# A change to a kernel

A Trainium2 kernel in Tile. Each change is traced through the code before it is run; then its result is given, and at the end why.

## The inputs

From the reference program:

~~~python
D_MODEL = 2048
BATCH = 1
SEQ = 512
DEPTH = 1
PLE_DIM = 256
ATTN_WIDTH = D_MODEL // 2
CONV_WIDTH = D_MODEL - ATTN_WIDTH
HEAD_DIM = 64
N_Q_HEADS = ATTN_WIDTH // HEAD_DIM
N_KV_HEADS = 4
GQA_GROUP = N_Q_HEADS // N_KV_HEADS
KV_WIDTH = N_KV_HEADS * HEAD_DIM
WINDOW = 128
BLOCK = 128
ROT_DIM = HEAD_DIM // 4
ROPE_THETA = 500000.0
CONV_K = 3
CONV_GROUPS = 16
EPS = 1e-6
NEG_INF = -1e30
SEG_WIDTHS = (ATTN_WIDTH, KV_WIDTH, KV_WIDTH, ATTN_WIDTH,
              CONV_WIDTH, CONV_WIDTH, CONV_WIDTH, CONV_WIDTH)
IN_WIDTH = sum(SEG_WIDTHS)
SPLITS = [int(v) for v in np.cumsum(SEG_WIDTHS)[:-1]]
kernel_name = "hymba_swa_sink_shortconv_ple"
_drawn_inputs = setup_inputs
def setup_inputs(seed: int = 0) -> dict:
    key = jax.random.key(seed)
    ks = jax.random.split(key, 16)
    f32 = jnp.float32
    nrm = lambda k, shape, scale: jax.random.normal(k, shape, f32) * scale
    return {
        "x": nrm(ks[0], (BATCH, SEQ, D_MODEL), 1.0),
        "p": nrm(ks[1], (DEPTH, BATCH, SEQ, PLE_DIM), 1.0),
        "norm_gain": 1.0 + nrm(ks[2], (DEPTH, D_MODEL), 0.02),
        "w_in": nrm(ks[3], (DEPTH, D_MODEL, IN_WIDTH), D_MODEL ** -0.5),
        "q_norm_gain": 1.0 + nrm(ks[4], (DEPTH, HEAD_DIM), 0.02),
        "k_norm_gain": 1.0 + nrm(ks[5], (DEPTH, HEAD_DIM), 0.02),
        "attn_sinks": nrm(ks[6], (DEPTH, N_Q_HEADS), 0.5),
        "conv_w": nrm(ks[7], (DEPTH, CONV_K, CONV_WIDTH), CONV_K ** -0.5),
        "w_out": nrm(ks[8], (DEPTH, D_MODEL, D_MODEL), D_MODEL ** -0.5),
        "ple_gate_norm_gain": 1.0 + nrm(ks[9], (DEPTH, D_MODEL), 0.02),
        "w_ple_gate": nrm(ks[10], (DEPTH, D_MODEL, D_MODEL), D_MODEL ** -0.5),
        "b_ple_gate": nrm(ks[11], (DEPTH, D_MODEL), 0.01),
        "w_ple_proj": nrm(ks[12], (DEPTH, PLE_DIM, D_MODEL), PLE_DIM ** -0.5),
        "ple_norm_gain": 1.0 + nrm(ks[13], (DEPTH, D_MODEL), 0.02),
    }
def setup_inputs(seed=0):
    import zlib
    import numpy as np
    out = dict(_drawn_inputs(seed))
    spreads = {}
    factors = {'norm_gain': 3.79,
     'q_norm_gain': 180.33,
     'k_norm_gain': 154.707,
     'attn_sinks': 200.0,
     'ple_gate_norm_gain': 200.0,
     'b_ple_gate': 200.0,
     'ple_norm_gain': 200.0}
    for name, (base, spread) in spreads.items():
        noise = np.random.default_rng([zlib.crc32(name.encode()), seed]).standard_normal(out[name].shape)
        drawn = base * np.exp(spread * noise) if base else spread * noise
        out[name] = __import__('jax').numpy.asarray(drawn.astype(out[name].dtype))
    for name, factor in factors.items():
        out[name] = (out[name] * factor).astype(out[name].dtype)
    return out
~~~

## The kernel

This version passes the check below. Parts that the changes do not touch are left out, as marked.

~~~python
from contextlib import ExitStack
import numpy as np
import concourse.bass as bass
import concourse.tile as tile
from concourse import mybir
from concourse._compat import with_exitstack
F32 = mybir.dt.float32
F32R = mybir.dt.float32r
AF = mybir.ActivationFunctionType
ALU = mybir.AluOpType
P = 128
T = 512
D = 2048
KT = D // P
NB = T // P
HD = 64
NH = 16
NKV = 4
ROT = 16
EPS = 1e-6
NEG = -1e30
TQ, TK, TV, TGA, TCB, TCC, TCH, TGC = 0, 8, 10, 12, 20, 28, 36, 44
NIN = 52
def f32(ap):
    return ap.bitcast(F32)
@with_exitstack
def hymba_layer(ctx: ExitStack, tc: tile.TileContext, io):
    nc = tc.nc
    PSUM = bass.MemoryType.PSUM
    ctx.enter_context(tc.manual_schedule(engines={mybir.EngineType.PE}))
    const = ctx.enter_context(tc.tile_pool(name="const", bufs=1))
    dram = ctx.enter_context(tc.tile_pool(name="dram", bufs=1, space=bass.MemoryType.DRAM))
    small = ctx.enter_context(tc.tile_pool(name="small", bufs=4))
    rowp = ctx.enter_context(tc.tile_pool(name="rowp", bufs=4))
    big = ctx.enter_context(tc.tile_pool(name="big", bufs=31))
    ps_t = ctx.enter_context(tc.tile_pool(name="ps_t", bufs=2, space=PSUM))
    wide = ctx.enter_context(ExitStack())
    wsp = wide.enter_context(tc.tile_pool(name="wsp", bufs=4, side="right"))
    wraw = wide.enter_context(tc.tile_pool(name="wraw", bufs=3, side="right"))
    hsp = wide.enter_context(tc.tile_pool(name="hsp", bufs=32, side="right"))
    ps_s = wide.enter_context(tc.tile_pool(name="ps_s", bufs=1, space=PSUM))
    ps_o = wide.enter_context(tc.tile_pool(name="ps_o", bufs=1, space=PSUM))
    ps_m = wide.enter_context(tc.tile_pool(name="ps_m", bufs=1, space=PSUM))
    ps_g_stack = ctx.enter_context(ExitStack())
    ps_g = ps_g_stack.enter_context(tc.tile_pool(name="ps_g", bufs=2, space=PSUM, side="right"))
    def cload(name, shape):
        t = const.tile(shape, F32, name=name)
        nc.gpsimd.dma_start(t, io[name])
        return t
    order = [TQ + i for i in range(8)]
# ... lines 51 to 53 left out
    E_AT = (0, 2, 4, 6)
# ... lines 55 to 62 left out
    RAW_AHEAD, SPLIT_AHEAD = 2, 3
    xt = []
    def load_x():
        xt.append(big.tile([P, T], F32, tag="big", name="x"))
        nc.sync.dma_start(xt[-1], io["x"][len(xt) - 1])
    def fetch(s):
        for j in range(min(s // 2 + RAW_AHEAD + 1, len(jobs))):
            if j not in raws:
                raws[j] = wraw.tile([P, 8, P], F32, name="raw")
                if j < 8:
                    for c in (slice(0, 4), slice(4, 8)):
                        load_x()
                        nc.sync.dma_start(raws[j][:, c], jobs[j][:, c])
                else:
                    nc.sync.dma_start(raws[j], jobs[j])
    def want(s, ahead):
        fetch(s)
        ahead = ahead if s > 5 else 0
        for j in range(min(s + ahead + 1, 2 * len(jobs))):
            if j not in splits:
                raw = raws[j // 2][:, (j % 2) * 4 : (j % 2) * 4 + 4]
                wh = wsp.tile([P, 4, P], F32R, name="wh")
                wl = wsp.tile([P, 4, P], F32R, name="wl")
                nc.scalar.copy(wh, raw)
                nc.vector.tensor_tensor(wl, raw, f32(wh), op=ALU.subtract)
                splits[j] = (wh, wl)
        return splits[s]
    def split_tile(src, scale=None, name="s", pool=None):
        pool, tag = (big, "big") if pool is None else (pool, "h")
        h = pool.tile([P, T], F32R, tag=tag, name=name + "h")
        l = pool.tile([P, T], F32R, tag=tag, name=name + "l")
        if scale is None:
            nc.scalar.copy(h, src)
            nc.vector.tensor_tensor(l, src, f32(h), op=ALU.subtract)
        else:
            nc.scalar.activation(h, src, AF.Copy, scale=scale)
            nc.vector.scalar_tensor_tensor(l, src, scale, f32(h), op0=ALU.mult, op1=ALU.subtract)
        return h, l
    later = []
    clock = [0]
    def at(when, fn):
        later.append((when, len(later), fn))
    def tick():
        clock[0] += 1
        for item in sorted(x for x in later if x[0] <= clock[0]):
            later.remove(item)
            item[2]()
    def flush():
        while later:
            tick()
    def mm3(ps, wh, wl, ah, al, first, last):
        nc.tensor.matmul(ps, wh, ah, start=first, stop=False)
        nc.tensor.matmul(ps, wh, al, start=False, stop=False)
        nc.tensor.matmul(ps, wl, ah, start=False, stop=last)
    job = [0]
    def next_job(ahead=SPLIT_AHEAD):
        job[0] += 1
        return want(job[0] - 1, ahead)
    def gemm_tile(acts, mid=None):
        ps = ps_g.tile([P, T], F32, name="psg")
        for k in range(KT):
            if k == KT // 2 and mid:
                mid()
            if k % 4 == 0:
                wh, wl = next_job()
            ah, al = acts[k]
            mm3(ps, wh[:, k % 4, :], wl[:, k % 4, :], ah, al, k == 0, k == KT - 1)
            if k % 2:
                tick()
        return ps
    const.tile([P, 8], F32, name="pad")
    half_neg = const.tile([P, 32], F32, name="half_neg")
    nc.vector.memset(half_neg, -0.5)
    zeros = big.tile([P, P], F32, tag="big", name="zeros")
    nc.vector.memset(zeros, 0.0)
    nc.scalar.activation(half_neg[:, 31:], zeros[:, :1], AF.Copy, bias=-0.5)
    warm_ps = ps_o.tile([P, P], F32, name="pso")
    for _ in range(10):
        nc.tensor.matmul(warm_ps, zeros, zeros, start=True, stop=True)
    ind = const.tile([P, 2 * P], F32R, name="ind")
    for c in range(2):
        nc.vector.tensor_copy(ind[:, c * P : (c + 1) * P], zeros)
    norm_g = const.tile([P, KT], F32, name="norm_gain")
    nc.sync.dma_start(norm_g, io["norm_gain"])
    ident = cload("ident", [P, P])
    gate_g = cload("ple_gate_norm_gain", [P, KT])
# ... lines 149 to 151 left out
    nsink = const.tile([P, NH], F32, name="nsink")
    def half_sums(pm, hl, t, first, last):
        w = ind[:, P - 2 * t : 2 * P - 2 * t]
        nc.tensor.matmul(pm, w, hl[0], start=first, stop=False)
        nc.tensor.matmul(pm, w, hl[1], start=False, stop=last)
    def take_rows(pm, rows):
        sb = big.tile([rows, T], F32, tag="big", name="rowsum")
        nc.scalar.copy(sb, pm[:rows])
        return sb
    def to_tokens(sb):
        rows = sb.shape[0]
        pt = ps_m.tile([P, T], F32, name="psm")
        out = pt[:, : NB * rows].rearrange("p (b r) -> p b r", r=rows)
        for b in range(NB):
            nc.tensor.transpose(out[:, b, :], sb[:, b * P : (b + 1) * P], ident[:rows, :rows])
        return out
    def rstd(ms, n, out):
        nc.vector.tensor_scalar(ms, ms, 1.0 / n, EPS, op0=ALU.mult, op1=ALU.add)
        width = int(np.prod(ms.shape[1:]))
        e = half_neg[:, :width]
        if len(ms.shape) == 3:
            e = e.rearrange("p (a b) -> p a b", a=ms.shape[1])
        nc.gpsimd.tensor_tensor(out, ms, e, op=ALU.pow)
    tok = {}
    def token_rstd(name, sq, out, when):
        def sums():
            pm = ps_o.tile([P, T], F32, name="pso")
            half_sums(pm, hl, 0, True, True)
            tok["s"] = take_rows(pm, 2)
        def turn():
            ms = small.tile([P, NB], F32, name="ms")
            nc.vector.tensor_reduce(ms, to_tokens(tok["s"]), axis=mybir.AxisListType.X, op=ALU.add)
            r = tok[name] = const.tile([P, NB], F32, name="r_" + name)
            rstd(ms, D, r)
            tok["rb"] = big.tile([P, NB, P], F32, tag="big", name="rb")
            nc.vector.tensor_copy(tok["rb"], r.unsqueeze(2).broadcast_to([P, NB, P]))
        def rows():
            pb = ps_m.tile([P, T], F32, name="psm")
            for b in range(NB):
                nc.tensor.transpose(pb[:, b * P : (b + 1) * P], tok["rb"][:, b, :], ident)
            nc.scalar.copy(out, pb)
# ... lines 193 to 195 left out
    acc = rowp.tile([P, T], F32, tag="rows", name="acc_x")
    hs = []
    head = ExitStack()
    head.enter_context(tc.manual_schedule(engines={mybir.EngineType.Activation, mybir.EngineType.DVE}))
    k_ps = ps_s.tile([P, 4, 2 * P], F32, name="pss").rearrange("p (t a) b -> p t (a b)", t=2)
    kv_ps = [k_ps[:, 0], k_ps[:, 1]] + [ps_t.tile([P, T], F32, name="pst") for _ in range(2)]
    for k in range(KT):
# ... lines 203 to 214 left out
        else:
            sq = big.tile([P, T], F32, tag="big", name="sq_x")
# ... lines 217 to 222 left out
    rx = rowp.tile([P, T], F32, tag="rows", name="rows_x")
    rx2 = rowp.tile([P, T], F32, tag="rows", name="rows_xx")
    rx2_tok = const.tile([P, NB], F32, name="rx2_tok")
    def x_squared():
        nc.vector.tensor_tensor(rx2_tok, tok["x"], tok["x"], op=ALU.mult)
        nc.vector.tensor_tensor(rx2, rx, rx, op=ALU.mult)
# ... lines 229 to 231 left out
    mixraw = [None] * 16
    with ExitStack() as att:
        tab = att.enter_context(tc.tile_pool(name="tab", bufs=1))
        ap = att.enter_context(tc.tile_pool(name="ap", bufs=2))
        cw = att.enter_context(tc.tile_pool(name="cw", bufs=2))
        mask = tab.tile([P, 2 * P], F32, name="mask")
        nc.gpsimd.dma_start(mask, io["mask"])
        cos = tab.tile([P, T], F32, name="cos")
        sin = tab.tile([P, T], F32, name="sin")
# ... lines 241 to 244 left out
        vv = tab.tile([P, NB, NKV, 2, HD], F32R, name="vv")
        nscale = tab.tile([P, NB, NH], F32, name="nscale")
        def squares(ps):
            sq = big.tile([P, T], F32, tag="big", name="sqh")
            nc.scalar.activation(sq, ps, AF.Square)
            return sq
        def head_scale(rows, out):
            shape = [P, NB, rows.shape[0]]
            ms = small.tile(shape, F32, name="msh")
            nc.vector.tensor_tensor(
                ms, to_tokens(rows), rx2_tok.unsqueeze(2).broadcast_to(shape), op=ALU.mult
            )
            rstd(ms, HD, ms)
            nc.vector.tensor_tensor(out, ms, tok["x"].unsqueeze(2).broadcast_to(shape), op=ALU.mult)
        def rotate(ps, g):
            t1 = big.tile([P, T], F32, tag="big", name="rot")
            sh = cw.tile([P, T], F32, tag="cw", name="shf", bufs=4)
            nc.vector.stream_shuffle(sh, ps, shuf)
            nc.vector.scalar_tensor_tensor(t1, ps, g[:, 0:1], cos, op0=ALU.mult, op1=ALU.mult)
            nc.vector.scalar_tensor_tensor(sh, sh, g[:, 1:2], sin, op0=ALU.mult, op1=ALU.mult)
            nc.vector.tensor_tensor(t1, t1, sh, op=ALU.add)
            return t1
# ... lines 267 to 269 left out
        rk = small.tile([P, NB, NKV], F32, name="rk")
        rbs = []
        def sum_k():
            pm = ps_o.tile([P, T], F32, name="pso")
            for t in range(2):
                half_sums(pm, sqs[t], t, t == 0, t == 1)
            tok["k"] = take_rows(pm, 4)
        def scale_k():
            head_scale(tok["k"], rk)
            for t in range(2):
                r = rk[:, :, 2 * t : 2 * t + 2]
                rbs.append(big.tile([P, NB, 2, HD], F32, tag="big", name="rkb"))
                nc.vector.tensor_copy(rbs[t], r.unsqueeze(3).broadcast_to([P, NB, 2, HD]))
        def finish_k(t):
            pb = ps_m.tile([P, T], F32, name="psm")
# ... lines 285 to 288 left out
            for hf in range(2):
                j = 2 * t + hf
                own, oth = slice(hf * HD, hf * HD + HD), slice((1 - hf) * HD, (1 - hf) * HD + HD)
                khh[j] = big.tile([P, T], F32R, tag="big", name="khh")
                kll[j] = big.tile([P, T], F32R, tag="big", name="kll")
# ... lines 294 to 301 left out
        for t in range(2):
            def scale_v(t=t):
                vt = tok["v", t] = big.tile([P, T], F32, tag="big", name="vt")
                nc.vector.tensor_tensor(vt, kv_ps[2 + t], rx, op=ALU.mult)
            def finish_v(t=t):
                vt = tok["v", t]
                pb = ps_m.tile([P, T], F32, name="psm")
                for b in range(NB):
                    nc.tensor.transpose(pb[:, b * P : (b + 1) * P], vt[:, b * P : (b + 1) * P], ident)
                src = pb.rearrange("p (b j d) -> p b j d", b=NB, j=2)
                hi, lo = vv[:, :, 2 * t : 2 * t + 2, 0, :], vv[:, :, 2 * t : 2 * t + 2, 1, :]
                nc.scalar.copy(hi, src)
                nc.vector.tensor_tensor(lo, src, f32(hi), op=ALU.subtract)
# ... lines 315 to 317 left out
        def q_tile(t):
            ps = gemm_tile(hs)
            sq = split_tile(squares(ps))
            def sum_q():
                if t % 4 == 0:
                    tok["q"] = ps_o.tile([P, T], F32, name="pso")
                half_sums(tok["q"], sq, t % 4, t % 4 == 0, t % 4 == 3)
                if t % 4 == 3:
                    tok["q"] = take_rows(tok["q"], 8)
            def scale_q():
                sl = nscale[:, :, 2 * t - 6 : 2 * t + 2]
                head_scale(tok["q"], sl)
                nc.vector.tensor_scalar(sl, sl, -(HD**-0.5), None, op0=ALU.mult)
# ... lines 331 to 334 left out
            for hf in range(2):
                own, oth = slice(hf * HD, hf * HD + HD), slice((1 - hf) * HD, (1 - hf) * HD + HD)
                st = big.tile([P, T], F32R, tag="big", name="qst")
# ... lines 338 to 340 left out
        def attention(j, n, when):
            lo = 0 if n else P
            cell = {}
            def scores():
                sc = ps_s.tile([P, 4, 2 * P], F32, name="pss")
# ... lines 346 to 350 left out
                t = ap.tile([P, 4, 2 * P], F32, name="prob")
                negm = small.tile([P, 4], F32, name="negm")
                sums = small.tile([P, 4], F32, name="sums")
                sk = small.tile([P, 4], F32, name="sk")
# ... lines 355 to 372 left out
            def turn():
                cell["pt"] = []
                for kt in range(lo // P, 2):
                    pt_ = ps_t.tile([P, T], F32, name="pst")
                    for r in range(4):
                        nc.tensor.transpose(
                            pt_[:, r * P : (r + 1) * P], cell["t"][:, r, kt * P : (kt + 1) * P], ident
                        )
                    h = ap.tile([P, T], F32R, name="pth_a", bufs=2)
                    l = ap.tile([P, T], F32R, name="ptl_a", bufs=2)
                    nc.scalar.copy(h, pt_)
                    nc.vector.tensor_tensor(l, pt_, f32(h), op=ALU.subtract)
                    cell["pt"].append((n - 1 + kt, h, l))
            def values():
                po = ps_o.tile([P, 4, P], F32, name="pso")
# ... lines 388 to 392 left out
                up = cw.tile([P, 4, P], F32, tag="cw", name="up", bufs=4)
                nc.scalar.copy(up[HD:], po[HD:])
                for r in range(4):
                    m = 2 * j + r // 2
                    if mixraw[m] is None:
                        mixraw[m] = big.tile([P, T], F32, tag="big", name="attn")
# ... lines 399 to 410 left out
        for i in range(8):
            ps = gemm_tile(hs)
            zc = cw.tile([P, T], F32, tag="cw", name="zc", bufs=4)
            nc.vector.tensor_tensor(zc, ps, rx2, op=ALU.mult)
            ps = gemm_tile(hs)
            u = cw.tile([P, T + 2], F32, tag="u", name="u", bufs=2)
            nc.gpsimd.memset(u[:, 0:2], 0.0)
            nc.vector.tensor_tensor(u[:, 2:], ps, zc, op=ALU.mult)
            y = big.tile([P, T], F32, tag="big", name="yconv")
            nc.vector.tensor_scalar(y, u[:, 0:T], convw[:, 0, i : i + 1], None, op0=ALU.mult)
            for s in (1, 2):
                nc.vector.scalar_tensor_tensor(
                    y, u[:, s : s + T], convw[:, s, i : i + 1], y, op0=ALU.mult, op1=ALU.add
                )
            ps = gemm_tile(hs)
            nc.vector.tensor_tensor(y, ps, y, op=ALU.mult)
            nc.vector.tensor_tensor(y, y, rx, op=ALU.mult)
            mixraw[8 + i] = y
        flush()
    fx = ctx.enter_context(tc.tile_pool(name="fx", bufs=21, reuse_waits="tile"))
    homes = {"big": big, "rows": rowp, "fx": fx}
    room = {"big": 0, "rows": 0, "fx": 0}
    tt, stt = nc.vector.tensor_tensor, nc.vector.scalar_tensor_tensor
    def slot(name, home=None):
        if home is None:
            home = max(room, key=room.get)
            assert room[home] > 0
            room[home] -= 1
        return home, homes[home].tile([P, 2, 2 * P], F32R, tag=home, name=name)
    def make_forms(raw, tmp, name, pick=lambda: None):
        out, g = {}, {}
        def one(key, src):
            s = slot(name, pick())
            h, l = s[1][:, 0], s[1][:, 1]
            nc.scalar.copy(h, src)
            tt(l, src, f32(h), op=ALU.subtract)
            out[key] = ([s[0]], h, l)
        def two(keys, src):
            hs_, ls_ = slot(name, pick()), slot(name, pick())
            h, l = (s[1].rearrange("p a b -> p (a b)") for s in (hs_, ls_))
            nc.scalar.copy(h, src)
            tt(l, src, f32(h), op=ALU.subtract)
            for i, key in enumerate(keys):
                half = slice(i * 2 * P, (i + 1) * 2 * P)
                out[key] = ([hs_[0], ls_[0]] if i else [], h[:, half], l[:, half])
        def block(i, j):
            return raw[j][:, i * 2 * P : (i + 1) * 2 * P]
        def g1():
            g["57"] = tmp()
            tt(g["57"][:, : 2 * P], block(1, 1), block(1, 0), op=ALU.subtract)
            one(1, block(0, 0))
        def g5():
            one(5, g["57"][:, : 2 * P])
        def g63():
            g["63"] = tmp()
            g6, g3 = g["63"][:, : 2 * P], g["63"][:, 2 * P :]
            stt(g6, block(0, 0), -1.0, g["57"][:, : 2 * P], op0=ALU.mult, op1=ALU.subtract)
            stt(g3, block(0, 1), -1.0, g6, op0=ALU.mult, op1=ALU.subtract)
        def f63():
            two((6, 3), g["63"])
        def g7():
            tt(g["57"][:, 2 * P :], block(0, 0), block(1, 0), op=ALU.subtract)
            one(7, g["57"][:, 2 * P :])
        def f24():
            two((2, 4), raw[1])
        return out, [g1, g5, g63, f63, g7, f24]
    def btile(name):
        return big.tile([P, T], F32, tag="big", name=name)
    pts = []
    for k in range(2):
        pt = btile("pt")
        nc.gpsimd.dma_start(pt, io["p"][k])
        pts.append(split_tile(pt, name="pts"))
    esq = const.tile([P, NB, 4], F32, name="esq")
    e_dram = [[dram.tile([P, 2, T], F32, name=f"e{t}{n}") for n in range(4)] for t in range(2)]
    def e_block(n):
        pg = btile("pg")
        nc.gpsimd.dma_start(pg, io["ple_norm_gain"][:, n * T : (n + 1) * T])
        ws = [next_job(ahead) for ahead in (2, 1)]
        for t in range(NB):
            ps = ps_t.tile([P, T], F32, name="pst")
            for k, (wh, wl) in enumerate(ws):
                wh, wl = (w.rearrange("p a b -> p (a b)") for w in (wh, wl))
                h, l = (a[:, t * P : (t + 1) * P] for a in pts[k])
                for i, (a, w) in enumerate(((h, wh), (l, wh), (h, wl))):
                    nc.tensor.matmul(ps, a, w, start=k == 0 and i == 0, stop=k == 1 and i == 2)
            e = btile("e")
            nc.scalar.activation(e, ps, AF.Square, accum_out=esq[:, t, n : n + 1])
            e = btile("e")
            tt(e, ps, pg, op=ALU.mult)
            nc.gpsimd.dma_start(e_dram[t // 2][n][:, t % 2], e)
    mixf = []
    def gate_rows(i, ps):
        s = btile("gate") if i < 13 else rowp.tile([P, T], F32, tag="rows", name="gate")
        tt(s, ps, rx, op=ALU.mult)
        nc.scalar.activation(s, s, AF.Silu)
        return s
    for i in range(16):
        ps = gemm_tile(hs, mid=(lambda i=i: e_block(E_AT.index(i))) if i in E_AT else None)
        if i == 15:
            break
        tt(mixraw[i], gate_rows(i, ps), mixraw[i], op=ALU.mult)
        if i % 2:
            home = "fx" if i < 6 else "big"
            tmp = btile if i < 12 else lambda name: rowp.tile([P, T], F32, tag="rows", name=name)
            out, work = make_forms(mixraw[i - 1 : i + 1], lambda: tmp("g"), "mix", lambda: home)
            for piece in work:
                piece()
            mixf.append(out)
    wide.close()
    def inv_rms(sq, name):
        ms = small.tile([P, NB], F32, name="ms")
        nc.vector.tensor_reduce(ms, sq, axis=mybir.AxisListType.X, op=ALU.add)
        r = const.tile([P, NB], F32, name="r_" + name)
        rstd(ms, D, r)
        return r
    r_e = inv_rms(esq, "e")
    ps_abc = [ctx.enter_context(tc.tile_pool(name=f"ps_{i}", bufs=1, space=PSUM, reuse_waits="tile")) for i in range(2)]
    quad = ctx.enter_context(tc.tile_pool(name="quad", bufs=4, side="right", reuse_waits="tile"))
    wx = ctx.enter_context(tc.tile_pool(name="wx", bufs=4, side="right", reuse_waits="tile"))
    wy = ctx.enter_context(tc.tile_pool(name="wy", bufs=4, side="right", reuse_waits="tile"))
    spl = ctx.enter_context(tc.tile_pool(name="spl", bufs=3, side="right", reuse_waits="tile"))
    ws_ = ctx.enter_context(tc.tile_pool(name="ws", bufs=2, side="right", reuse_waits="tile"))
    io_p = ctx.enter_context(tc.tile_pool(name="io_p", bufs=6, side="right", reuse_waits="tile"))
    E = mybir.EngineType
    ctx.enter_context(tc.manual_schedule(engines={E.PE, E.Activation, E.DVE, E.SP, E.Pool}))
    def itile(name):
        return io_p.tile([P, T], F32, tag="io", name=name)
    def qtile(name):
        return quad.tile([P, 2, T], F32, tag="q", name=name)
    groups = [(io["w_out"], 0), (io["w_out"], 1), (io["w_ple_gate"], 0), (io["w_ple_gate"], 1)]
    chunks = [(0, 1, 2, 3), (0, 1, 2, 3), (0, 1, 3, 2), (0, 1, 3, 2)]
    T1_BY_DMA = {(1, c) for c in range(4)} | {(2, c) for c in (0, 1, 3)}
    steps = []
    for g in range(4):
        c0, c1, c2, c3 = chunks[g]
        if g in (0, 3):
            order = [(f, c) for c in chunks[g] for f in (1, 5)]
        elif g == 1:
            order = [(f, c) for f in (1, 5) for c in chunks[g]]
        else:
            order = [(f, c) for f in (1, 5) for c in (c0, c1, c2)] + [(1, c3), (5, c3)]
        order += [(f, c) for c in chunks[g] for f in (6, 3)]
        order += [(7, c) for c in chunks[g]]
        order += [(f, c) for c in chunks[g] for f in (2, 4)]
        steps += [(g, f, c) for f, c in order]
    steps[-3], steps[-2] = steps[-2], steps[-3]
    at_step = {s: i for i, s in enumerate(steps)}
    PER = len(steps) // 4
    loads = {wx: [], wy: [], ws_: []}
    for g in range(4):
        w, n = groups[g]
        by = sorted(chunks[g], key=lambda c: at_step[g, 1, c])
        loads[wx] += [((g, "x", c), w[n, 0, 0, c], at_step[g, 1, c], at_step[g, 4, c]) for c in by]
        loads[wy] += [((g, "y", c), w[n, 0, 1, c], at_step[g, 5, c], at_step[g, 7, c]) for c in by]
        for r, f0, f in ((1, 6, 3), (0, 2, 4)):
            loads[ws_] += [((g, "s", r, c), w[n, 1, r, c], at_step[g, f0, c], at_step[g, f, c]) for c in chunks[g]]
    got, weights = {}, []
    held = {pool: [] for pool in loads}
    SLOTS = {wx: 4, wy: 4, ws_: 2}
    def load_more():
        while True:
            ready = [
                (loads[p][0][2], i) for i, p in enumerate(loads)
                if loads[p] and (len(held[p]) < SLOTS[p] or held[p][-SLOTS[p]] < len(weights))
            ]
            if not ready:
                return
            pool = list(loads)[min(ready)[1]]
            key, src, _, last = loads[pool].pop(0)
            held[pool].append(last)
            t = got[key] = pool.tile([P, 2, T], F32, tag="w", name="w" + key[1])
            nc.sync.dma_start(t, src)
    def add_block(t, g, r, c):
        w, n = groups[g]
        nc.gpsimd.dma_start(t, w[n, r, 1, c], accum_op=ALU.add)
    def prepare(upto):
        while len(weights) <= min(upto, len(steps) - 1):
            load_more()
            g, f, c = steps[len(weights)]
            x = got[g, "x", c]
            if f == 5 and (g, c) not in T1_BY_DMA:
                tt(x, x, got[g, "y", c], op=ALU.add)
            if f in (6, 4):
                tt(x, x, got[g, "s", 1 if f == 6 else 0, c], op=ALU.add)
            src = {3: lambda: got[g, "s", 1, c], 2: lambda: got[g, "s", 0, c], 7: lambda: got[g, "y", c]}.get(f, lambda: x)()
            wl = spl.tile([P, 2, T], F32R, name="wl")
            wh = spl.tile([P, 2, T], F32R, name="wh")
            nc.scalar.copy(wh, src)
            tt(wl, src, f32(wh), op=ALU.subtract)
            weights.append((wh, wl))
            if f == 1 and (g, c) in T1_BY_DMA:
                add_block(x, g, 0, c)
        load_more()
    before, after = {}, {}
    def soon(table, s, fn, *args):
        table.setdefault(s, []).append((fn, args))
    def forms_at(target, j, raw, name, when, tmp=None, pick=lambda: None):
        target[j], work = make_forms(raw, tmp or (lambda: itile("g")), name, pick)
        for s, piece in zip(when, work):
            soon(after, s, piece)
    psum = {}
    def run_step(s, forms):
        g, f, c = steps[s]
        for fn, args in before.pop(s, ()):
            fn(*args)
        prepare(s + 2)
        acc = {1: "a", 6: "a", 7: "a", 4: "a", 5: "b", 3: "b", 2: "c"}[f]
        start = f in (1, 5, 2)
        mine = [x for x in steps if x[:2] == (g, f)]
        first, last = c == mine[0][2], c == mine[-1][2]
        if start and first:
            psum[g, acc] = ps_abc[("abc".index(acc) + g) % 3].tile([P, 2, T], F32, name="psp")
        ps = psum[g, acc]
        wh, wl = weights[s]
        def products(t, f=f, c=c, wh=wh, wl=wl, first=first, last=last):
            for i in range(2):
                _, h, l = forms[2 * c + i][f]
                h, l = (a[:, t * P : (t + 1) * P] for a in (h, l))
                for n, (a, w) in enumerate(((h, wh), (l, wh), (h, wl))):
                    nc.tensor.matmul(
                        ps[:, t], a, w[:, i], start=start and first and i == 0 and n == 0,
                        stop=last and i == 1 and n == 2, skip_group_check=not start,
                    )
        if s == len(steps) - 2:
            tail_products.append(products)
            products(0)
        elif s == len(steps) - 1:
            products(0)
            tail_products[0](1)
            products(1)
        else:
            for t in range(2):
                products(t)
        if g % 2:
            for i in range(2):
                for home in forms[2 * c + i][f][0]:
                    room[home] += 1
        while s in after:
            for fn, args in after.pop(s):
                fn(*args)
    tail_products = []
    x2_dram = [[dram.tile([P, 2, T], F32, name=f"x2{t}{n}") for n in range(4)] for t in range(2)]
    x2sq = const.tile([P, NB, 4], F32, name="x2sq")
    tokens = io["x_tok"].rearrange("b p n -> p b n")
    def part(ap, t, n):
        return ap[:, 2 * t : 2 * t + 2, n * T : (n + 1) * T]
    x2q = {}
    def out_group(g):
        s0 = g * PER
        def new(t, n):
            x2q[t, 2 * g + n] = qtile("x2")
            return x2q[t, 2 * g + n]
        def take(t, n, acc, sign):
            nc.scalar.activation(new(t, n), psum[g, acc], AF.Copy, scale=sign)
        def join(t, n, acc, op):
            q = x2q[t, 2 * g + n]
            tt(q, q, psum[g, acc], op=op)
        def add_x(t, n):
            nc.gpsimd.dma_start(x2q[t, 2 * g + n], part(tokens, t, 2 * g + n), accum_op=ALU.add)
        def load_x(t, n):
            nc.sync.dma_start(new(t, n), part(tokens, t, 2 * g + n))
        def done(t, n):
            x = x2q[t, 2 * g + n]
            for b in range(2):
                nc.scalar.activation(
                    itile("junk"), x[:, b], AF.Square, accum_out=x2sq[:, 2 * t + b, 2 * g + n : 2 * g + n + 1]
                )
            nc.gpsimd.dma_start(x2_dram[t][2 * g + n], x)
        a1 = max(at_step[g, 1, c] for c in range(4))
        soon(before, a1 + 1, take, 0, 0, "a", 1.0)
        soon(after, a1 + 1, add_x, 0, 0)
        soon(before, s0 + 8, take, 1, 1, "b", -1.0)
        soon(after, s0 + 8, add_x, 1, 1)
        soon(before, s0 + 15, take, 0, 1, "a", -1.0)
        soon(after, s0 + 16, join, 0, 1, "b", ALU.subtract)
        soon(after, s0 + 17, add_x, 0, 1)
        soon(after, s0 + 18, load_x, 1, 0)
        soon(before, s0 + 20, join, 1, 1, "a", ALU.subtract)
        soon(after, s0 + 20, done, 1, 1)
        soon(after, s0 + 22, done, 0, 1)
        soon(after, s0 + 27, join, 0, 0, "c", ALU.add)
        soon(after, s0 + 28, join, 1, 0, "a", ALU.add)
        soon(after, s0 + 28, done, 0, 0)
        soon(after, s0 + 29, done, 1, 0)
    gatef, turned = {}, {}
    def reload(t, n):
        x2q[t, n] = qtile("x2")
        nc.sync.dma_start(x2q[t, n], x2_dram[t][n])
    def turn(j, t):
        src = x2q[t, j // 2]
        pt = ps_t.tile([P, 2, 2, P], F32, name="pst")
        for i in range(2):
            for b in range(2):
                f = (2 * j + i) % 4
                nc.tensor.transpose(pt[:, i, b], src[:, b, f * P : (f + 1) * P], ident)
        if j not in turned:
            turned[j] = [itile("x2t") for _ in range(2)]
        for i in range(2):
            nc.scalar.activation(
                turned[j][i][:, t * 2 * P : (t + 1) * 2 * P], pt[:, i].rearrange("p b t -> p (b t)"),
                AF.Copy, scale=gate_g[:, 2 * j + i : 2 * j + i + 1],
            )
    def x2_forms(j, when):
        forms_at(gatef, j, turned[j], "x2s", when)
    s1, s2 = PER, 2 * PER
    for j, when, start in (
        (0, (4, 5), (5, 6, 6, 7, 8, 9)),
        (1, (7, 8), (9, 10, 10, 11, 12, 13)),
        (2, (12, 14), (14, 15, 16, 16, 17, 17)),
        (3, (13, 15), (18, 18, 18, 19, 19, 20)),
        (6, (23, 21), (24, 24, 25, 25, 26, 26)),
        (7, (24, 22), (27, 27, 28, 28, 29, 29)),
        (4, (30, 30), (31, 31, 31, 32, 32, 32)),
        (5, (31, 32), (33, 33, 33, 34, 34, 34)),
    ):
        for t in range(2):
            soon(after, s1 + when[t], turn, j, t)
        soon(after, s1 + max(when), x2_forms, j, [s1 + s for s in start])
    soon(after, s1 + 9, reload, 0, 1)
    soon(after, s1 + 10, reload, 1, 1)
    r_2, n_2 = [], []
    def token_scale():
        r_2.append(inv_rms(x2sq, "x2"))
        n_2.append(const.tile([P, NB], F32, name="nr_x2"))
        nc.vector.tensor_scalar(n_2[0], r_2[0], -1.0, None, op0=ALU.mult)
    soon(after, s2 + 3, token_scale)
    out = io["out"].rearrange("b p n -> p b n")
    def gate_group(g):
        s0 = g * PER
        q, ext = {}, {}
        def column(r, t, b):
            return r[:, 2 * t + b : 2 * t + b + 1]
        def load_b():
            ext["b"] = itile("gb")
            nc.sync.dma_start(ext["b"], io["b_ple_gate"][2 * (g - 2)][:, 0])
        def take(t, n, acc, r):
            q[t, n] = qtile("z")
            for b in range(2):
                nc.scalar.activation(q[t, n][:, b], psum[g, acc][:, b], AF.Copy, scale=column(r[0], t, b))
        def add_b(t, n):
            nc.gpsimd.dma_start(q[t, n], io["b_ple_gate"][2 * (g - 2) + n], accum_op=ALU.add)
        def join(t, n, acc, r):
            z = q[t, n]
            for b in range(2):
                stt(z[:, b], psum[g, acc][:, b], column(r[0], t, b), z[:, b], op0=ALU.mult, op1=ALU.add)
        def whole(t, n, b, cols=slice(0, T)):
            stt(
                q[t, n][:, b, cols], psum[g, "a"][:, b, cols], column(r_2[0], t, b), ext["b"][:, cols],
                op0=ALU.mult, op1=ALU.add,
            )
        def load_e(t, n):
            ext[t, n] = [itile("e") for _ in range(2)]
            for b in range(2):
                nc.sync.dma_start(ext[t, n][b], e_dram[t][2 * (g - 2) + n][:, b])
        def sigmoid(t, n):
            nc.scalar.activation(q[t, n], q[t, n], AF.Sigmoid)
        def times_e(t, n, b, cols=slice(0, T)):
            z = q[t, n]
            stt(z[:, b, cols], z[:, b, cols], column(r_e, t, b), ext[t, n][b][:, cols], op0=ALU.mult, op1=ALU.mult)
        def add_x2(t, n):
            nc.gpsimd.dma_start(q[t, n], x2_dram[t][2 * (g - 2) + n], accum_op=ALU.add)
        def store(t, n):
            nc.gpsimd.dma_start(part(out, t, 2 * (g - 2) + n), q[t, n])
        def finish(t, n, s):
            soon(after, s, sigmoid, t, n)
            for b in range(2):
                soon(after, s + 1, times_e, t, n, b)
            soon(after, s + 1, add_x2, t, n)
            soon(after, s + 5, store, t, n)
        a1 = max(at_step[g, 1, c] for c in range(4))
        soon(before, a1 + 1, take, 0, 0, "a", r_2)
        soon(after, a1 + 2, add_b, 0, 0)
        soon(before, s0 + 8, take, 1, 1, "b", n_2)
        soon(after, s0 + 9, add_b, 1, 1)
        soon(before, s0 + 15, take, 0, 1, "a", n_2)
        soon(after, s0 + 15, load_e, 1, 1)
        soon(after, s0 + 16, join, 0, 1, "b", n_2)
        soon(after, s0 + 17, add_b, 0, 1)
        soon(after, s0 + 17, load_e, 0, 1)
        soon(before, s0 + 20, join, 1, 1, "a", n_2)
        finish(1, 1, s0 + 20)
        finish(0, 1, s0 + 21)
        soon(after, s0 + 22, load_b)
        soon(after, s0 + 23, load_e, 0, 0)
        def new_z():
            q[1, 0] = qtile("z")
        if g == 2:
            soon(after, s0 + 25, load_e, 1, 0)
            soon(after, s0 + 27, join, 0, 0, "c", r_2)
            soon(after, s0 + 28, new_z)
            for b in range(2):
                soon(after, s0 + 28, whole, 1, 0, b)
            finish(0, 0, s0 + 28)
            finish(1, 0, s0 + 29)
            return
        def spare(name):
            home = max(room, key=room.get)
            room[home] -= 1
            return homes[home].tile([P, T], F32, tag=home, name=name)
        def load_x2(t, n):
            ext["x2", t, n] = [spare("xb") for _ in range(2)]
            for b in range(2):
                nc.sync.dma_start(ext["x2", t, n][b], x2_dram[t][2 + n][:, b])
        def piece(t, n, b, cols=slice(0, T)):
            z = q[t, n][:, b, cols]
            nc.scalar.activation(z, z, AF.Sigmoid)
            times_e(t, n, b, cols)
            tt(z, z, ext["x2", t, n][b][:, cols], op=ALU.add)
            nc.sync.dma_start(part(out, t, 2 + n)[:, b, cols], z)
        def tail():
            for b in range(2):
                for h in range(2):
                    c = slice(h * 2 * P, (h + 1) * 2 * P)
                    whole(1, 0, b, c)
                    piece(1, 0, b, c)
        soon(after, s0 + 21, load_x2, 0, 0)
        soon(after, s0 + 22, load_x2, 1, 0)
        soon(after, s0 + 24, load_e, 1, 0)
        soon(after, s0 + 25, join, 0, 0, "c", r_2)
        for b in range(2):
            soon(after, s0 + 26, piece, 0, 0, b)
        soon(after, s0 + 27, new_z)
        soon(after, s0 + 27, tail)
    for g in range(4):
        for i, c in enumerate(chunks[g]):
            soon(after, g * PER + 8 + i, lambda g=g, c=c: add_block(got[g, "y", c], g, 1, c))
    out_group(0)
    out_group(1)
    gate_group(2)
# ... lines 841 to 844 left out
    ps_abc.append(ctx.enter_context(tc.tile_pool(name="ps_2", bufs=1, space=PSUM, side="right", reuse_waits="tile")))
    last_mix = itile("mix")
    tt(last_mix, s, mixraw[15], op=ALU.mult)
    mixraw[15] = last_mix
    picks = iter(["big", "rows", "rows", "rows", "rows", "big", "big"])
    forms7 = {}
    forms_at(forms7, 7, mixraw[14:16], "mix", (0, 1, 2, 3, 4, 5), pick=lambda: next(picks))
    mixf.append(forms7[7])
    for s in range(len(steps)):
        run_step(s, mixf if s < s2 else gatef)
    while after:
        for fn, args in after.pop(min(after)):
            fn(*args)
def _layout(inputs):
    a = {k: np.asarray(v) for k, v in inputs.items()}
    def ktiles(w):
        k, n = w.shape
        w = w.reshape(2, k // 256, P, n // P, P).transpose(3, 0, 2, 1, 4)
        return np.ascontiguousarray(w).reshape(n // P, 2, P, k // 256, P)
    def blocks(w):
        w = w.reshape(4, 2, 2, P, D // 1024, 2, 512).transpose(4, 2, 5, 0, 3, 1, 6)
        return np.ascontiguousarray(w)
    def cols(v):
        return np.ascontiguousarray(v.reshape(-1, P).T)
    half = ROT // 2
    partner = np.arange(HD)
    partner[:half], partner[half:ROT] = np.arange(half, ROT), np.arange(half)
    inv = np.power(500000.0, -np.arange(half) * 2.0 / ROT).astype(np.float32)
    ang = (np.arange(T, dtype=np.float32)[None, :] * inv[:, None]).astype(np.float64)
    cos, sin = np.ones((HD, T)), np.zeros((HD, T))
    cos[:half], cos[half:ROT] = np.cos(ang), np.cos(ang)
# ... lines 876 to 880 left out
    return {
# ... lines 882 to 892 left out
        "ple_norm_gain": np.tile(a["ple_norm_gain"][0], (P, 1)),
        "q_norm_gain": np.stack([np.tile(a["q_norm_gain"][0], 2), np.tile(a["q_norm_gain"][0][partner], 2)], 1),
        "k_norm_gain": np.stack([np.tile(a["k_norm_gain"][0], 2), np.tile(a["k_norm_gain"][0][partner], 2)], 1),
        "attn_sinks": np.tile(a["attn_sinks"], (P, 1)),
        "conv_w": np.ascontiguousarray(a["conv_w"][0].reshape(3, 8, P).transpose(2, 0, 1)),
        "cos": np.tile(cos, (2, 1)).astype(np.float32),
        "sin": np.tile(sin, (2, 1)).astype(np.float32),
# ... lines 900 to 902 left out
def build(arrays):
    import concourse.bacc as bacc
    nc = bacc.Bacc("TRN2", target_bir_lowering=False, num_devices=1)
    io = {
        n: nc.dram_tensor(f"in_{n}", v.shape, mybir.dt.from_np(v.dtype), kind="ExternalInput").ap()
        for n, v in arrays.items()
    }
    io["out"] = nc.dram_tensor("out_t", (NB, P, D), F32, kind="ExternalOutput").ap()
    with tile.TileContext(nc) as tc:
        hymba_layer(tc, io)
    return nc
def kernel(**inputs):
    from concourse.bass_utils import run_bass_kernel_spmd
    arrays = _layout(inputs)
    nc = build(arrays)
    r = run_bass_kernel_spmd(nc, [{f"in_{n}": v for n, v in arrays.items()}], core_ids=[0])
    return r.results[0]["out_t"].reshape(1, T, D)
~~~

## The check

Each version is built for the chip and then run in the instruction-level simulator with its race detector on. The run must end, and the outputs must be finite and agree with the reference within bounds. A version can fail by a data race, a semaphore race, a deadlock, NaN or inf, wrong values, a read of memory that it has not written, or a refusal by the build. The simulator fills memory that was never written with NaN and refuses most reads of bytes that still belong to an earlier tile. Tile gives a tile its slot at its first write; tiles of one tag take their slots in the order in which the code first writes them, while other ready work may be reordered; a deadlock over slots is found when the kernel is built.

## Change 1, to the kernel above

~~~diff
--- before.py
+++ after.py
@@ -437,7 +437,7 @@
             assert room[home] > 0
             room[home] -= 1
         return home, homes[home].tile([P, 2, 2 * P], F32R, tag=home, name=name)
-    def make_forms(raw, tmp, name, pick=lambda: None):
+    def make_forms(raw, tmp, name, pick=lambda: None, drop=lambda tile: None, move=None):
         out, g = {}, {}
         def one(key, src):
             s = slot(name, pick())
@@ -468,11 +468,21 @@
             stt(g3, block(0, 1), -1.0, g6, op0=ALU.mult, op1=ALU.subtract)
         def f63():
             two((6, 3), g["63"])
+            drop(g["63"])
         def g7():
             tt(g["57"][:, 2 * P :], block(0, 0), block(1, 0), op=ALU.subtract)
             one(7, g["57"][:, 2 * P :])
+            drop(g["57"])
+            drop(raw[0])
         def f24():
-            two((2, 4), raw[1])
+            src = raw[1]
+            if move is not None:
+                src = move("g")
+                nc.scalar.copy(src, raw[1])
+                drop(raw[1])
+            two((2, 4), src)
+            if move is None:
+                drop(raw[1])
         return out, [g1, g5, g63, f63, g7, f24]
     def btile(name):
         return big.tile([P, T], F32, tag="big", name=name)
@@ -530,8 +540,8 @@
     wx = ctx.enter_context(tc.tile_pool(name="wx", bufs=4, side="right", reuse_waits="tile"))
     wy = ctx.enter_context(tc.tile_pool(name="wy", bufs=4, side="right", reuse_waits="tile"))
     spl = ctx.enter_context(tc.tile_pool(name="spl", bufs=3, side="right", reuse_waits="tile"))
-    ws_ = ctx.enter_context(tc.tile_pool(name="ws", bufs=2, side="right", reuse_waits="tile"))
-    io_p = ctx.enter_context(tc.tile_pool(name="io_p", bufs=6, side="right", reuse_waits="tile"))
+    ws_ = ctx.enter_context(tc.tile_pool(name="ws", bufs=3, side="right", reuse_waits="tile"))
+    io_p = ctx.enter_context(tc.tile_pool(name="io_p", bufs=4, side="right", reuse_waits="tile"))
     E = mybir.EngineType
     ctx.enter_context(tc.manual_schedule(engines={E.PE, E.Activation, E.DVE, E.SP, E.Pool}))
     def itile(name):
@@ -544,9 +554,7 @@
     steps = []
     for g in range(4):
         c0, c1, c2, c3 = chunks[g]
-        if g in (0, 3):
-            order = [(f, c) for c in chunks[g] for f in (1, 5)]
-        elif g == 1:
+        if g != 2:
             order = [(f, c) for f in (1, 5) for c in chunks[g]]
         else:
             order = [(f, c) for f in (1, 5) for c in (c0, c1, c2)] + [(1, c3), (5, c3)]
@@ -567,7 +575,7 @@
             loads[ws_] += [((g, "s", r, c), w[n, 1, r, c], at_step[g, f0, c], at_step[g, f, c]) for c in chunks[g]]
     got, weights = {}, []
     held = {pool: [] for pool in loads}
-    SLOTS = {wx: 4, wy: 4, ws_: 2}
+    SLOTS = {wx: 4, wy: 4, ws_: 3}
     def load_more():
         while True:
             ready = [
@@ -584,15 +592,24 @@
     def add_block(t, g, r, c):
         w, n = groups[g]
         nc.gpsimd.dma_start(t, w[n, r, 1, c], accum_op=ALU.add)
+    summed = [0]
+    def sums(upto):
+        while summed[0] <= min(upto, len(steps) - 1):
+            g, f, c = steps[summed[0]]
+            before_it = {5: 1, 6: 5, 4: 6}.get(f)
+            if before_it and at_step[g, before_it, c] >= len(weights):
+                return
+            load_more()
+            if before_it and (f, g, c) not in [(5, *x) for x in T1_BY_DMA]:
+                x = got[g, "x", c]
+                tt(x, x, got[(g, "y", c) if f == 5 else (g, "s", 1 if f == 6 else 0, c)], op=ALU.add)
+            summed[0] += 1
     def prepare(upto):
         while len(weights) <= min(upto, len(steps) - 1):
             load_more()
+            sums(len(weights))
             g, f, c = steps[len(weights)]
             x = got[g, "x", c]
-            if f == 5 and (g, c) not in T1_BY_DMA:
-                tt(x, x, got[g, "y", c], op=ALU.add)
-            if f in (6, 4):
-                tt(x, x, got[g, "s", 1 if f == 6 else 0, c], op=ALU.add)
             src = {3: lambda: got[g, "s", 1, c], 2: lambda: got[g, "s", 0, c], 7: lambda: got[g, "y", c]}.get(f, lambda: x)()
             wl = spl.tile([P, 2, T], F32R, name="wl")
             wh = spl.tile([P, 2, T], F32R, name="wh")
@@ -605,15 +622,12 @@
     before, after = {}, {}
     def soon(table, s, fn, *args):
         table.setdefault(s, []).append((fn, args))
-    def forms_at(target, j, raw, name, when, tmp=None, pick=lambda: None):
-        target[j], work = make_forms(raw, tmp or (lambda: itile("g")), name, pick)
-        for s, piece in zip(when, work):
-            soon(after, s, piece)
     psum = {}
     def run_step(s, forms):
         g, f, c = steps[s]
         for fn, args in before.pop(s, ()):
             fn(*args)
+        sums(s + 4)
         prepare(s + 2)
         acc = {1: "a", 6: "a", 7: "a", 4: "a", 5: "b", 3: "b", 2: "c"}[f]
         start = f in (1, 5, 2)
@@ -697,43 +711,53 @@
     def reload(t, n):
         x2q[t, n] = qtile("x2")
         nc.sync.dma_start(x2q[t, n], x2_dram[t][n])
-    def turn(j, t):
-        src = x2q[t, j // 2]
-        pt = ps_t.tile([P, 2, 2, P], F32, name="pst")
+    homes_of = {}
+    def spare(name):
+        home = max(room, key=room.get)
+        assert room[home] > 0
+        room[home] -= 1
+        t = homes[home].tile([P, T], F32, tag=home, name=name)
+        homes_of[id(t)] = home, t
+        return t
+    def let_go(t):
+        room[homes_of.pop(id(t))[0]] += 1
+    def turn(j, tile, drop, move):
+        raw = [tile("x2t") for _ in range(2)]
         for i in range(2):
-            for b in range(2):
-                f = (2 * j + i) % 4
-                nc.tensor.transpose(pt[:, i, b], src[:, b, f * P : (f + 1) * P], ident)
-        if j not in turned:
-            turned[j] = [itile("x2t") for _ in range(2)]
-        for i in range(2):
+            pt = ps_t.tile([P, 4, P], F32, name="pst")
+            f = (2 * j + i) % 4
+            for b in range(4):
+                nc.tensor.transpose(pt[:, b], x2q[b // 2, j // 2][:, b % 2, f * P : (f + 1) * P], ident)
             nc.scalar.activation(
-                turned[j][i][:, t * 2 * P : (t + 1) * 2 * P], pt[:, i].rearrange("p b t -> p (b t)"),
-                AF.Copy, scale=gate_g[:, 2 * j + i : 2 * j + i + 1],
+                raw[i], pt.rearrange("p b t -> p (b t)"), AF.Copy, scale=gate_g[:, 2 * j + i : 2 * j + i + 1]
             )
-    def x2_forms(j, when):
-        forms_at(gatef, j, turned[j], "x2s", when)
+        gatef[j], work = make_forms(raw, lambda: tile("g"), "x2s", drop=drop, move=move)
+        turned[j] = dict(zip(("1", "5", "g63", "63", "7", "24"), work))
+    def pieces(j, names):
+        for n in names.split():
+            turned[j].pop(n)()
     s1, s2 = PER, 2 * PER
-    for j, when, start in (
-        (0, (4, 5), (5, 6, 6, 7, 8, 9)),
-        (1, (7, 8), (9, 10, 10, 11, 12, 13)),
-        (2, (12, 14), (14, 15, 16, 16, 17, 17)),
-        (3, (13, 15), (18, 18, 18, 19, 19, 20)),
-        (6, (23, 21), (24, 24, 25, 25, 26, 26)),
-        (7, (24, 22), (27, 27, 28, 28, 29, 29)),
-        (4, (30, 30), (31, 31, 31, 32, 32, 32)),
-        (5, (31, 32), (33, 33, 33, 34, 34, 34)),
+    for j, when, plan in (
+        (0, 3, {4: "1 5", 5: "g63 63", 6: "7", 7: "24"}),
+        (1, 7, {8: "1 5", 9: "g63", 10: "63 7", 11: "24"}),
+        (2, 11, {12: "1 5", 13: "g63 63", 14: "7 24"}),
+        (3, 14, {15: "1 5", 16: "g63 63", 17: "7", 18: "24"}),
+        (6, 22, {23: "1 5", 32: "g63", 33: "63", 36: "7", 44: "24"}),
+        (7, 23, {24: "1 5", 34: "g63", 35: "63", 41: "7", 45: "24"}),
+        (4, 29, {30: "1 5", 37: "g63", 38: "63", 42: "7", 50: "24"}),
+        (5, 30, {31: "1 5", 39: "g63", 40: "63", 43: "7", 46: "24"}),
     ):
-        for t in range(2):
-            soon(after, s1 + when[t], turn, j, t)
-        soon(after, s1 + max(when), x2_forms, j, [s1 + s for s in start])
-    soon(after, s1 + 9, reload, 0, 1)
-    soon(after, s1 + 10, reload, 1, 1)
+        where = (spare, let_go, itile if j == 4 else None) if j >= 4 else (itile, lambda t: None, None)
+        soon(after, s1 + when, turn, j, *where)
+        for s, names in plan.items():
+            soon(after, s1 + s, pieces, j, names)
+    for t in range(2):
+        soon(after, s1 + 8 + t, reload, t, 1)
     r_2, n_2 = [], []
     def token_scale():
         r_2.append(inv_rms(x2sq, "x2"))
         n_2.append(const.tile([P, NB], F32, name="nr_x2"))
-        nc.vector.tensor_scalar(n_2[0], r_2[0], -1.0, None, op0=ALU.mult)
+        nc.gpsimd.tensor_scalar(n_2[0], r_2[0], -1.0, None, op0=ALU.mult)
     soon(after, s2 + 3, token_scale)
     out = io["out"].rearrange("b p n -> p b n")
     def gate_group(g):
@@ -759,8 +783,8 @@
                 q[t, n][:, b, cols], psum[g, "a"][:, b, cols], column(r_2[0], t, b), ext["b"][:, cols],
                 op0=ALU.mult, op1=ALU.add,
             )
-        def load_e(t, n):
-            ext[t, n] = [itile("e") for _ in range(2)]
+        def load_e(t, n, tile=itile):
+            ext[t, n] = [tile("e") for _ in range(2)]
             for b in range(2):
                 nc.sync.dma_start(ext[t, n][b], e_dram[t][2 * (g - 2) + n][:, b])
         def sigmoid(t, n):
@@ -792,22 +816,18 @@
         finish(1, 1, s0 + 20)
         finish(0, 1, s0 + 21)
         soon(after, s0 + 22, load_b)
-        soon(after, s0 + 23, load_e, 0, 0)
+        soon(after, s0 + 23, load_e, 0, 0, itile if g == 2 else spare)
         def new_z():
             q[1, 0] = qtile("z")
         if g == 2:
-            soon(after, s0 + 25, load_e, 1, 0)
             soon(after, s0 + 27, join, 0, 0, "c", r_2)
             soon(after, s0 + 28, new_z)
             for b in range(2):
                 soon(after, s0 + 28, whole, 1, 0, b)
             finish(0, 0, s0 + 28)
-            finish(1, 0, s0 + 29)
+            soon(after, s0 + 29, load_e, 1, 0)
+            finish(1, 0, s0 + 31)
             return
-        def spare(name):
-            home = max(room, key=room.get)
-            room[home] -= 1
-            return homes[home].tile([P, T], F32, tag=home, name=name)
         def load_x2(t, n):
             ext["x2", t, n] = [spare("xb") for _ in range(2)]
             for b in range(2):
@@ -819,14 +839,16 @@
             tt(z, z, ext["x2", t, n][b][:, cols], op=ALU.add)
             nc.sync.dma_start(part(out, t, 2 + n)[:, b, cols], z)
         def tail():
-            for b in range(2):
-                for h in range(2):
-                    c = slice(h * 2 * P, (h + 1) * 2 * P)
+            z = q[1, 0]
+            for b, parts in ((0, 1), (1, 2)):
+                cols = [slice(h * T // parts, (h + 1) * T // parts) for h in range(parts)]
+                for c in cols:
                     whole(1, 0, b, c)
+                for c in cols:
                     piece(1, 0, b, c)
         soon(after, s0 + 21, load_x2, 0, 0)
         soon(after, s0 + 22, load_x2, 1, 0)
-        soon(after, s0 + 24, load_e, 1, 0)
+        soon(after, s0 + 24, load_e, 1, 0, spare)
         soon(after, s0 + 25, join, 0, 0, "c", r_2)
         for b in range(2):
             soon(after, s0 + 26, piece, 0, 0, b)
@@ -834,7 +856,7 @@
         soon(after, s0 + 27, tail)
     for g in range(4):
         for i, c in enumerate(chunks[g]):
-            soon(after, g * PER + 8 + i, lambda g=g, c=c: add_block(got[g, "y", c], g, 1, c))
+            soon(after, g * PER + 6 + 2 * i, lambda g=g, c=c: add_block(got[g, "y", c], g, 1, c))
     out_group(0)
     out_group(1)
     gate_group(2)
@@ -847,9 +869,10 @@
     tt(last_mix, s, mixraw[15], op=ALU.mult)
     mixraw[15] = last_mix
     picks = iter(["big", "rows", "rows", "rows", "rows", "big", "big"])
-    forms7 = {}
-    forms_at(forms7, 7, mixraw[14:16], "mix", (0, 1, 2, 3, 4, 5), pick=lambda: next(picks))
-    mixf.append(forms7[7])
+    out7, work = make_forms(mixraw[14:16], lambda: itile("g"), "mix", lambda: next(picks))
+    mixf.append(out7)
+    for i, piece in enumerate(work):
+        soon(after, i, piece)
     for s in range(len(steps)):
         run_step(s, mixf if s < s2 else gatef)
     while after:
~~~

### Trace

1. The hunks, in order.
- `make_forms` gains `drop` and `move`. `f24` may first copy `raw[1]` to a moved tile.
- Pool `ws` goes from 2 to 3 buffers of [P,2,T] F32, and `io_p` from 6 to 4 of [P,T] F32.
- Groups 0 and 3 now run all of f=1, then all of f=5. `SLOTS[ws_]` becomes 3.
- New `sums` does the DVE adds into x early. `prepare` calls it, and `run_step` calls `sums(s + 4)`.
- `forms_at` goes. `turn` handles all four token blocks. `spare`/`let_go` borrow slots of big, rows and fx. A new plan of pieces is laid out, and reloads move to s1+8 and s1+9.
- `n_2` is computed on gpsimd. `load_e` takes a tile source. Group 2's last finish moves to s0+31. `tail` is re-cut.
- y's `add_block` moves to +6+2i. The last mix forms are queued directly.

2. Space. ws adds 1 × 2·512·4 = 4096 bytes per partition, and io_p removes 2 × 2048 = 4096. The net is 0 on the right side. `pt` [P,4,P] F32 is 2048 bytes, one bank, as the old [P,2,2,P] was.

3. Step numbers. Each group has 8+8+4+8 = 28 steps, so PER=28, s1=28, s2=56, s3=84, with 112 steps in all. The swap leaves 108=(2,·), 109=(2,·), 110=(4,·), 111=(4,·).

4. Can `sums` touch a tile not yet in `got`? At the start of step s, W=len(weights)=s+2 for s>=1. For f=6 of chunk i the index is s0+8+2i, reached with W=s0+6+2i. The slot for ("s",1,c_i) with i=3 needs held[-3], whose last is s0+9, and W is s0+12. For i=0..2 it needs the previous group's lasts s0-5, s0-3 and s0-1, all below W. For f=4 the index is s0+21+2i with W=s0+19+2i. At i=3 it needs s0c0's last, s0+21 < s0+25. In group 3 the f=4 indices are s0+26 and s0+27, with W=s0+24 and s0+25, still above 21. No KeyError.

5. Can x be summed before its earlier split? `if before_it and at_step[g, before_it, c] >= len(weights): return` blocks that for 5 after 1, 6 after 5 and 4 after 6. In `prepare`, index len(weights) always has its predecessor prepared, so the sum is not missed. `summed[0] += 1` keeps it from happening twice. The f=5 entries in T1_BY_DMA are skipped, and their DMA is still issued after the f=1 split. Group 2's chunk 2 has (1,2) at 62 and (5,2) at 63, so its sum waits until 62 is split and then runs.

6. y's timing. The non-DMA f=5 sum must read y before `add_block` changes it. In groups 0 and 3 it is written by `sums(s + 4)` at run step s0+i. The add comes after s0+6+2i. Group 2's chunk 2 sums by s0+5 and adds at s0+12. f=7 is split at s0+14+i, and the last add is at s0+12. Both orders hold, and Tile tracks the tile accesses.

7. PSUM under the new group order. For groups 0 and 3, a1=s0+3. `take` of "a" precedes step s0+4 (acc b), and the next write to a is step s0+8. Group 3's b uses index (1+3)%3=1, group 2's c, first written at 88 and last read by `join` after 83. Group 3's a uses index 0, group 2's b, last read after 72. Group 3's c uses index 2 at 104, group 2's a, last read by `whole` after 84. No tile is still needed.

8. Quad pool, 4 slots. The old (·,1) tiles end at `done` (20, 22), and (·,0) at turn(1), after 35. New tiles come at: (0,2) before 32, (1,3) before 36, reloads after 36 and 37. That makes four live. (0,3) is wanted before 43, while turn(3) is after 42, so both reloads are finished. (1,2) follows after 46, giving four. Group 2: takes before 63, 64 and 71, new_z after 84, stores after 81, 82, 89 and 92. Group 3 takes before 88 (three live), 92 (three) and 99, and new_z comes after 111. Never above four.

9. io_p, now 4 slots. Is there an overflow that would deadlock?
- Start: last_mix, g57 and g63 make three.
- j=0: two x2t after 31, g57 at 32, g63 at 33. Four live; g63 ends at 33. Piece 24 at 35 is queued ahead of turn(1), which is also at 35.
- j=1: turn 35, g57 at 36, g63 at 37, 63 and 7 at 38, 24 at 39 ahead of turn(2). j=2 ends at 42 ahead of turn(3), and j=3 ends at 46.
- Junk tiles fall after 20, 22, 28, 29, 48, 50, 56 and 57, outside the full stretches.
- Group 2: e(1,1) at 71 and e(0,1) at 73 make four until 77. At 78 the move tile is third and dies inside `f24`. `load_b` at 78, then e(0,0) at 79, make three. b dies at 84, e(0,0) at 85, and e(1,0) starts at 85.
- Group 3: e(1,1) 99, e(0,1) 101, used at 105 and 106, then b. The others use `spare`.
The peak is exactly four, so this suspicion closes.

10. Borrowed slots, by `room`. Mix forms occupy 56 = 31+4+21 slots. Room gains per step: 2 at 28..35, 4 at 37, 39, 41, 43, 2 at 44..47, 4 at 49, 51, 53, 55. For the room total after each step's actions:
- 32: 8; 36: 7; 42: 7; 46: 10; 49: 16.
- 50 turn(6): 14; 51 with turn(7): 13; 52: 10; 55: 18.
- 57 turn(4): 16; 58: 11; 59: 8; 60: 7; 61: 6; 62: 5; 63: 4; 64: 5; 65: 4; 66: 3; 67: 2.
- 68 (j5 "63"): takes 2, reaching 0, and returns 1.
- 69 (j7 "7"): takes 1, returns 2, giving 2; 70: 3; 71: 4; 72: 3; 73: 2; 74: 1.
- 78 (j4 "24"): `drop(raw[1])` first makes 2, then `two` takes 2, leaving 0.
`assert room[home] > 0` never trips. That last piece is why `move` exists: without it room would be 1.

11. Is a slot returned before its tile's last read? `drop(g["63"])` follows both reads in `two`. `drop(g["57"])` and `drop(raw[0])` sit in `g7`, and every plan has g63 before 7 (j6: 32 then 36; j7: 34 then 41; j4: 37 then 42; j5: 39 then 43). raw[1] is last read in `f24`. `homes_of[id(t)] = home, t` keeps the object alive, so ids cannot be recycled.

12. Are forms ready? Group 2's chunk order is 0,1,3,2. Step 58 needs f1 of 6,7 (made 51, 52). Steps 62 and 63 need 4,5 (58, 59). Steps 68 and 69 need 6,7 (61, 63), and 70 and 71 need 4,5 (66, 68). Steps 74 and 75 need f7 of 6,7 (64, 69) and of 4,5 (70, 71). Steps 80..83 need 72, 73, 74 and 78. All earlier.

13. `turn` sources. (0,0) and (1,0) are joined by 27 and 28, and turn(0) is after 31. Turns 2 and 3 read reloads of 36 and 37, whose DRAM tiles were stored at 20 and 22. Turn(6) at 50 reads (0,3), joined at 44 and added at 45. Turn(4) at 57 reads (1,2), joined at 56. Block b maps to x2q[b//2][:, b%2], and pt flattens to token order, matching the old halves.

14. The gpsimd `tensor_scalar` works on SBUF [P,4] with an immediate, reading Pool's own `r_2`; no PSUM is touched. The Trainium skill "GPSIMD Engine Reference" warns that Pool instructions do not order cores. Here each partition reads what its own core wrote, and Tile adds the waits. x2sq is complete at 57, before 59.

15. Tail. For b=0 one slice 0:512, for b=1 two of 256. Each `whole` precedes its `piece`. e(1,0) comes at 108 and x2 at 106. `join` of c is at 109, where the swapped order ends c. Room is ample for eight spares.

16. Lines 841 to 844 are left out, so any use of a removed name there is unseen. Every count closes, some of them at exactly full. The riskiest new access is the borrowing of form slots at 68 and 78, closed by `drop(raw[1])` standing before `two((2, 4), src)`. The remaining risk is builder rules on the Pool operand. The forecast is a pass.

Verdict before the run: it passes the check (chance of passing: 88 in 100).

### Result

The version passed the check.

## Why change 1 passed

A near version deadlocked:

~~~text
DeadlockException: Deadlock detected!
Tile g_7536 (needed by I-7537, InstTensorCopy from kernel.py::481) is waiting for a slot of tag 'io' of pool 'io_p' (bufs=4); all of that tag's slots are held by e_7439, e_7440, e_7491, e_7492.
Tile wx_7567 (needed by I-7568, InstDMACopy from kernel.py::591) is waiting for a slot of tag 'w' of pool 'wx' (bufs=4); all of that tag's slots are held by wx_6869, wx_6925, wx_6991, wx_7522.
If the tiles on a line above must be live at the same time, raise bufs= for their tag or give some of them another tag.
  line 940, in kernel: nc = build(arrays)
  line 934, in build: with tile.TileContext(nc) as tc:
~~~

From that version to this one:

~~~diff
--- before.py
+++ after.py
@@ -745,8 +745,8 @@
         (6, 22, {23: "1 5", 32: "g63", 33: "63", 36: "7", 44: "24"}),
         (7, 23, {24: "1 5", 34: "g63", 35: "63", 41: "7", 45: "24"}),
-        (4, 29, {30: "1 5", 37: "g63", 38: "63", 42: "7", 46: "24"}),
-        (5, 30, {31: "1 5", 39: "g63", 40: "63", 43: "7", 47: "24"}),
+        (4, 29, {30: "1 5", 37: "g63", 38: "63", 42: "7", 50: "24"}),
+        (5, 30, {31: "1 5", 39: "g63", 40: "63", 43: "7", 46: "24"}),
     ):
-        where = (spare, let_go, itile if j == 5 else None) if j >= 4 else (itile, lambda t: None, None)
+        where = (spare, let_go, itile if j == 4 else None) if j >= 4 else (itile, lambda t: None, None)
         soon(after, s1 + when, turn, j, *where)
         for s, names in plan.items():
~~~

The tightest place is the four-slot `io_p` pool. In group 2, `load_e` takes two slots after step 71 and two after step 73. `times_e` releases the first pair at 77 and the second at 78.

The near version set `itile if j == 5` with `47: "24"`, so `move("g")` asked for a fifth slot after step 75. The message shows this: `g_7536` waits while four `e_` tiles hold every slot. `manual_schedule` keeps the copy to `g` ahead of the `sigmoid` and `times_e` work that would free them. The waiting `wx` tile is likely a consequence; the message does not name that link.

This version moves for `j == 4` at `50: "24"`, step 78. The (1,1) pair is already released, so `g` is third. It is queued before the (0,1) `times_e` and `load_b`, and ends inside `f24`. j=5 runs "24" at 74 without a move.

The move is still needed for the form slots: the room total is 1 before step 78, `drop(raw[1])` makes 2, and `two` takes 2.

The deciding rule, from the code and the message, is that a tile may not wait for a slot when the releases of all of its tag's slots stand behind its own write, or wait for work that stands behind it, in a fixed engine order.

The trace in hindsight. The forecast was right. Step 9 decided it: "e(1,1) at 71 and e(0,1) at 73 make four until 77", with the move tile third at 78. Step 10's room totals recount correctly.

Step 16 is false where it says the borrowing "at 68 and 78" is "closed by `drop(raw[1])`". The piece at 68 is j=5 "63", which never reaches that line; it fits because the room is 2 after step 67. `drop(raw[1])` covers 78 only. Step 16 also ranks form slots as riskiest, whereas the near version broke on `io_p`.

The result settles, for the check, the doubt about the Pool `tensor_scalar` operand and the unseen lines 841 to 844; a chip run is not run.

To carry over. When a piece of work that borrows a pool slot is moved between steps under a fixed engine order, list the live tiles of that pool at the new step and check that their releasing reads are queued earlier whenever the pool is full.
